# A change to a kernel

A Trainium2 kernel in Tile. Each change is traced through the code before it is run; then its result is given, and at the end why.

## The reference

~~~python
import math
import jax, jax.numpy as jnp
from jax import lax
import numpy as np
D_MODEL = 1024
BATCH = 1
SEQ = 2048
DEPTH = 1
HEAD_DIM = 64
CONV_WIDTH = D_MODEL // 2
CONV_GROUPS = CONV_WIDTH // HEAD_DIM
CONV_K = 3
LRU_WIDTH = D_MODEL
LRU_HEADS = LRU_WIDTH // HEAD_DIM
LRU_CONV_K = 4
LRU_C = 8.0
MIX_WIDTH = CONV_WIDTH + LRU_WIDTH
IN_COLS = 3 * CONV_WIDTH + 2 * LRU_WIDTH
D_FF = 4 * D_MODEL
EPS = 1e-6
kernel_name = "hymba_style_shortconv_rglru_block"
def rmsnorm(x, g):
    xf = x.astype(jnp.float32)
    y = xf * lax.rsqrt(jnp.mean(xf * xf, axis=-1, keepdims=True) + EPS)
    return (y * g.astype(jnp.float32)).astype(x.dtype)
def causal_dwconv(x, w):
    k_len = w.shape[0]
    s = x.shape[1]
    xp = jnp.pad(x, ((0, 0), (k_len - 1, 0), (0, 0)))
    y = w[0] * xp[:, 0:s]
    for k in range(1, k_len):
        y = y + w[k] * xp[:, k:k + s]
    return y
def block_diag_linear(x, w, b):
    bt, s, _ = x.shape
    xh = x.reshape(bt, s, LRU_HEADS, HEAD_DIM)
    y = jnp.einsum('bshi,hij->bshj', xh, w).reshape(bt, s, LRU_WIDTH)
    return y + b
def rg_lru(x, w_a, b_a, w_x, b_x, lam):
    r = jax.nn.sigmoid(block_diag_linear(x, w_a, b_a).astype(jnp.float32))
    i = jax.nn.sigmoid(block_diag_linear(x, w_x, b_x).astype(jnp.float32))
    log_a = -LRU_C * r * jax.nn.softplus(-lam.astype(jnp.float32))
    a = jnp.exp(log_a)
    mult = jnp.sqrt(-jnp.expm1(2.0 * log_a))
    bx = mult * (i * x.astype(jnp.float32))
    def combine(lhs, rhs):
        a1, b1 = lhs
        a2, b2 = rhs
        return a1 * a2, a2 * b1 + b2
    _, h = lax.associative_scan(combine, (a, bx), axis=1)
    return h.astype(x.dtype)
def setup_inputs(seed: int = 0) -> dict:
    key = jax.random.key(seed)
    ks = jax.random.split(key, 20)
    L = DEPTH
    nrm = jax.random.normal
    x = nrm(ks[0], (BATCH, SEQ, D_MODEL), jnp.float32)
    norm_mix_g = 1.0 + 0.02 * nrm(ks[1], (L, D_MODEL), jnp.float32)
    w_in = nrm(ks[2], (L, D_MODEL, IN_COLS), jnp.float32) * D_MODEL ** -0.5
    conv_w = nrm(ks[3], (L, CONV_K, CONV_WIDTH), jnp.float32) * CONV_K ** -0.5
    rnn_conv_w = nrm(ks[4], (L, LRU_CONV_K, LRU_WIDTH), jnp.float32) * LRU_CONV_K ** -0.5
    rnn_conv_b = 0.01 * nrm(ks[5], (L, LRU_WIDTH), jnp.float32)
    w_a = nrm(ks[6], (L, LRU_HEADS, HEAD_DIM, HEAD_DIM), jnp.float32) * HEAD_DIM ** -0.5
    b_a = 0.01 * nrm(ks[7], (L, LRU_WIDTH), jnp.float32)
    w_x = nrm(ks[8], (L, LRU_HEADS, HEAD_DIM, HEAD_DIM), jnp.float32) * HEAD_DIM ** -0.5
    b_x = 0.01 * nrm(ks[9], (L, LRU_WIDTH), jnp.float32)
    a_c = jax.random.uniform(ks[10], (L, LRU_WIDTH), jnp.float32, 0.9, 0.999)
    s = a_c ** (1.0 / LRU_C)
    lru_lambda = jnp.log(s) - jnp.log1p(-s)
    g_norm_conv = 1.0 + 0.02 * nrm(ks[11], (L, CONV_WIDTH), jnp.float32)
    g_norm_rnn = 1.0 + 0.02 * nrm(ks[12], (L, LRU_WIDTH), jnp.float32)
    w_out = nrm(ks[13], (L, MIX_WIDTH, D_MODEL), jnp.float32) * MIX_WIDTH ** -0.5
    norm_mlp_g = 1.0 + 0.02 * nrm(ks[14], (L, D_MODEL), jnp.float32)
    w_mlp_in = nrm(ks[15], (L, D_MODEL, D_FF), jnp.float32) * D_MODEL ** -0.5
    w_mlp_out = nrm(ks[16], (L, D_FF, D_MODEL), jnp.float32) * D_FF ** -0.5
    final_norm_g = 1.0 + 0.02 * nrm(ks[17], (D_MODEL,), jnp.float32)
    return {"x": x, "norm_mix_g": norm_mix_g, "w_in": w_in, "conv_w": conv_w,
            "rnn_conv_w": rnn_conv_w, "rnn_conv_b": rnn_conv_b,
            "w_a": w_a, "b_a": b_a, "w_x": w_x, "b_x": b_x,
            "lru_lambda": lru_lambda, "g_norm_conv": g_norm_conv,
            "g_norm_rnn": g_norm_rnn, "w_out": w_out, "norm_mlp_g": norm_mlp_g,
            "w_mlp_in": w_mlp_in, "w_mlp_out": w_mlp_out,
            "final_norm_g": final_norm_g}
def reference(x, norm_mix_g, w_in, conv_w, rnn_conv_w, rnn_conv_b, w_a, b_a,
              w_x, b_x, lru_lambda, g_norm_conv, g_norm_rnn, w_out,
              norm_mlp_g, w_mlp_in, w_mlp_out, final_norm_g):
    split_pts = [CONV_WIDTH, 2 * CONV_WIDTH, 3 * CONV_WIDTH,
                 3 * CONV_WIDTH + LRU_WIDTH]
    for l in range(DEPTH):
        h = rmsnorm(x, norm_mix_g[l])
        u = jnp.einsum('bsd,dc->bsc', h, w_in[l])
        gate_b, gate_c, v, x_r, g = jnp.split(u, split_pts, axis=-1)
        y_conv = gate_b * causal_dwconv(gate_c * v, conv_w[l])
        xr = causal_dwconv(x_r, rnn_conv_w[l]) + rnn_conv_b[l]
        y_rnn = rg_lru(xr, w_a[l], b_a[l], w_x[l], b_x[l], lru_lambda[l])
        y_rnn = y_rnn * jax.nn.gelu(g)
        y = jnp.concatenate([rmsnorm(y_conv, g_norm_conv[l]),
                             rmsnorm(y_rnn, g_norm_rnn[l])], axis=-1)
        x = x + jnp.einsum('bsc,cd->bsd', y, w_out[l])
        h = rmsnorm(x, norm_mlp_g[l])
        z = jnp.square(jax.nn.relu(jnp.einsum('bsd,df->bsf', h, w_mlp_in[l])))
        x = x + jnp.einsum('bsf,fd->bsd', z, w_mlp_out[l])
    return rmsnorm(x, final_norm_g)
_drawn_inputs = setup_inputs
def setup_inputs(seed=0):
    import zlib
    import numpy as np
    out = dict(_drawn_inputs(seed))
    spreads = {}
    factors = {'b_a': 28.086,
     'b_x': 21.869,
     'g_norm_conv': 82.129,
     'g_norm_rnn': 62.939,
     'norm_mlp_g': 13.776,
     'final_norm_g': 23.358}
    for name, (base, spread) in spreads.items():
        noise = np.random.default_rng([zlib.crc32(name.encode()), seed]).standard_normal(out[name].shape)
        drawn = base * np.exp(spread * noise) if base else spread * noise
        out[name] = __import__('jax').numpy.asarray(drawn.astype(out[name].dtype))
    for name, factor in factors.items():
        out[name] = (out[name] * factor).astype(out[name].dtype)
    return out
~~~

## The kernel

This version passes the check below. Parts that the changes do not touch are left out, as marked.

~~~python
from contextlib import ExitStack, nullcontext
import concourse.bass as bass
import concourse.tile as tile
from concourse import mybir
from concourse._compat import with_exitstack
from concourse.masks import make_identity
F32 = mybir.dt.float32
F32R = mybir.dt.float32r
AF = mybir.ActivationFunctionType
ALU = mybir.AluOpType
MUL, ADD, SUB, MAX = ALU.mult, ALU.add, ALU.subtract, ALU.max
P = 128
SEQ = 2048
D = 1024
KD = D // P
TB = 512
NB = SEQ // TB
NT = TB // P
# ... lines 19 to 21 left out
DFF = 4096
NS = DFF // 512
EPS = 1e-6
# ... lines 25 to 27 left out
AHEAD = 1
# ... lines 29 to 34 left out
ORDER = (1, 2, 6, 5, 7, 3, 4)
# ... lines 36 to 42 left out
ROWS = [
    ("norm_mix_g", 8),
    ("conv_w", 12),
    ("rnn_conv_w", 32),
    ("rnn_conv_b", 8),
    ("b_a", 8),
    ("b_x", 8),
# ... lines 50 to 55 stand in the diff
    ctx: ExitStack,
    tc: tile.TileContext,
# ... lines 58 to 64 stand in the diff
    x_t,
    params,
    gate_w,
    out,
):
    nc = tc.nc
    V = nc.vector
    x = x[0]
    w_out = w_out[0]
    w1 = w_mlp_in
    w2 = w_mlp_out[0]
    outf = out[0]
    cp = ctx.enter_context(tc.tile_pool(name="cp", bufs=1))
# ... lines 78 to 83 left out
    dp = ctx.enter_context(
        tc.tile_pool(name="dp", bufs=2, space=bass.MemoryType.DRAM)
# ... lines 86 to 91 left out
    def temp(name, shape=(P, 2, TB), dt=F32):
        return tp.tile(list(shape), dt, tag="t", name=name)
    def wtile(name, shape=(P, 2, TB), dt=F32):
        return wp.tile(list(shape), dt, tag="w", name=name)
    def psum(name, shape=(P, 2, TB)):
        return psp.tile(list(shape), F32, tag="ps", name=name)
    def wide(name, extra=0):
        return xp.tile([P, 2, 2 * TB + extra], F32, tag="x", name=name)
    def duo(name, shape):
        t = xp.tile([P, 2] + list(shape[1:]), F32, tag="x", name=name)
        return [t[:, 0], t[:, 1]]
# ... lines 103 to 105 left out
    def small(name):
        return sp.tile([P, NT], F32, tag=name, name=name)
    def pair(name):
        return sp.tile([P, 2 * NT], F32, tag=name, name=name)
    def load(dst, src):
        queued[0] = nc.sync.dma_start(dst, src).ins
    def spill(nm, t, queue=None):
        d = dp.tile(list(t.shape), F32, name="d_" + nm)
        (queue or nc.sync).dma_start(d, t)
        return d
# ... lines 116 to 119 left out
    def refill(nm, d, new=None):
        t = (new or temp)(nm, tuple(d.shape))
        nc.sync.dma_start(t, d)
        return t
# ... lines 124 to 129 left out
    units = []
    for n in SEQUENCE:
        f0, c0, f1, c1 = GROUPS[n]
        units.append((f0, halves(w_in, c0), WSHAPE, n))
        units.append((f1, halves(w_in, c1), WSHAPE, n))
# ... lines 135 to 141 stand in the diff
    kept = {}
    rawkept = {}
    cursor = [0]
    def round_off(hi, src, lo):
        nc.scalar.copy(hi, src)
        latest[0] = V.tensor_tensor(lo, src, hi.bitcast(F32), SUB).ins
# ... lines 148 to 156 left out
    def load_unit(u):
        if u < len(units) and u not in raws and u not in splits:
            nm, srcs, shape, _ = units[u]
            tiles = []
            for s in srcs:
                r = wtile("raw", shape)
                load(r, s)
                tiles.append(r)
            raws[u] = tiles
    def split_unit(u):
        if u >= len(units) or u in splits:
            return
        load_unit(u)
        rs = raws.pop(u)
        note_split(u, rs, [split_new(r, wtile, "w") for r in rs])
# ... lines 172 to 183 left out
    def take(nm, ahead=AHEAD):
# ... lines 185 to 210 left out
        ps = psum("ps_" + nm[0])
        for ks in (range(4), range(4, KD)):
# ... lines 213 to 219 left out
        pl = passes(y, w)
        for i, (ys, ws) in enumerate(pl):
# ... lines 222 to 229 left out
    ident = cp.tile([P, P], F32, name="ident")
# ... lines 231 to 234 left out
    xt = {}
    xtt = {}
    def x_rows(b, th, dh):
        r0 = b * TB + th * 256
# ... lines 239 to 242 left out
        for th in ths:
# ... lines 244 to 250 left out
    def x_half(b, t, dh):
        return xt[b, t // 2, dh][:, t % 2, :]
    def gain(src):
        g = temp("gain", (P, D))
        load(g, src[None, :].broadcast_to([P, D]))
        return g
    off = {}
    o = 0
    for nm, n in ROWS:
        off[nm] = o
        o += n
    prm = cp.tile([P, o], F32, name="prm")
    def par(nm, i):
        return prm[:, off[nm] + i : off[nm] + i + 1]
# ... lines 265 to 271 left out
    for k0, k1 in PIECES:
        sl = slice(k0 % 2, k0 % 2 + k1 - k0)
        load(xtt[0, k0 // 2][:, sl], x_t[0, k0 // 2][:, sl])
        sl = slice(k0 % 4, k0 % 4 + k1 - k0)
# ... lines 276 to 280 left out
    def rstd_of(dst, v, n):
        new = small if n <= NT else pair
        a, s, q = (new("rs_%s%d" % (c, n > NT))[:, :n] for c in "asq")
        V.tensor_scalar(a, v, 1.0 / D, EPS, MUL, ADD)
        root = nc.scalar.activation(s, a, AF.Sqrt)
# ... lines 286 to 291 left out
        V.tensor_scalar(q, q, -0.5, 1.5, MUL, ADD)
        V.tensor_mul(dst, s, q)
        return root.ins
    def root_of(dst, a):
        s = small("rs_s")[:, 0:1]
        q = small("rs_q")[:, 0:1]
        nc.scalar.activation(s, a, AF.Sqrt)
        V.reciprocal(s, s)
        V.scalar_tensor_tensor(q, s, a, s, MUL, MUL)
# ... lines 301 to 319 stand in the diff
        V.tensor_add(s2[0], s2[0], s2[1])
        return rstd_of(rs, s2[0], n)
    def diagonal(rs, n):
        diag = temp("diag", (P, 2, n, P), F32R)
        hi = sp.tile([P, n], F32R, tag="rs_hi", name="rs_hi")
        lo = sp.tile([P, n], F32, tag="rs_lo", name="rs_lo")
        V.tensor_copy(hi, rs)
        V.tensor_tensor(lo, rs, hi.bitcast(F32), SUB)
        for i, part in enumerate((hi.bitcast(F32), lo)):
# ... lines 329 to 334 left out
    def spread(rs, n, diag=None, ps=None):
# ... lines 336 to 339 left out
        for i in range(2):
            part = diag[:, i].rearrange("p n q -> p (n q)")
# ... lines 342 to 346 left out
    class Rows:
        def __init__(self, b, rs):
            self.b = b
            self.rs = rs
            self.s2 = [small("s2_%d" % i) for i in range(2)]
            self.raw = {}
        def fetch(self, ns=range(4)):
            for n in ns:
                self.raw[n] = temp("xq")
                load(self.raw[n], x_rows(self.b, n // 2, n % 2))
        def part(self, n):
            th, dh = n // 2, n % 2
            if n not in self.raw:
                self.fetch((n,))
            r = self.raw.pop(n)
            for k in range(2):
                c = 2 * th + k
                nc.scalar.activation(
                    r[:, k], r[:, k], AF.Square, accum_out=self.s2[dh][:, c : c + 1]
                )
        def factors(self):
            return norm_rows(self.s2, NT, self.rs)
# ... lines 369 to 387 left out
        for _ in range(WARM):
# ... lines 389 to 408 left out
        cursor[0] = 2
# ... lines 410 to 427 left out
        nc.scalar.activation(l_u, l_abs, AF.Exp, scale=-1.0)
# ... lines 429 to 447 left out
    class Lru:
        def __init__(self, c, new=temp):
            self.c = c
            self.j = c % 2
            self.new = new
# ... lines 453 to 490 left out
        def scan(self, behind=None, after=None):
# ... lines 492 to 503 left out
            V.scalar_tensor_tensor(v, v, 2.0, v, ADD, MUL)
            if behind:
                with tc.issue_after(last):
                    root = nc.scalar.activation(v, v, AF.Sqrt, scale=-1.0)
            else:
                root = nc.scalar.activation(v, v, AF.Sqrt, scale=-1.0)
            V.tensor_mul(gi, gi, v)
            V.tensor_tensor_scan(v, r, gi, state[:, c, :], MUL, ADD)
# ... lines 512 to 520 stand in the diff
        if acc is None:
            return q
        V.tensor_add(acc, acc, q)
        return acc
# ... lines 525 to 528 left out
    def load_gate(pr, raw=None):
# ... lines 530 to 547 left out
    def conv_short(pr, cv):
# ... lines 549 to 551 left out
        for j in range(2):
            c = c0 + j
            V.tensor_scalar(u[:, j, :], cv[:, j, 0 : 2 * TB], par("conv_w", c), None, MUL)
            for k in range(1, 3):
                V.scalar_tensor_tensor(
                    u[:, j, :],
                    cv[:, j, k : k + 2 * TB],
                    par("conv_w", 4 * k + c),
                    u[:, j, :],
                    MUL,
                    ADD,
# ... lines 563 to 573 stand in the diff
                q = temp("q", (P, 2 * TB))
                self.acc["A"] = add_sq(self.acc["A"], u[:, j, :], q)
                self.ys["A"].append(spill("yA", u[:, j, :], nc.gpsimd))
    class Late:
        def __init__(self, mix, u0, u1, g, gw):
            self.mix, self.u0, self.u1, self.g, self.gw = mix, u0, u1, g, gw
        def gate(self):
            self.u1.gate(self.gw)
        def scan(self, after=None):
            self.mix.out(self.u0, self.g)
            self.u1.scan(after=after)
        def out(self):
            self.mix.out(self.u1, self.g)
    def refill_u(d):
        return refill("u", d, lambda nm, shape: wide(nm))
    class Stats:
        def __init__(self, acc, n, nm):
            self.acc, self.n, self.nm = acc, n, nm
            self.ps = psum("sps", (P, 2 * NT))
        def sums(self, ts):
            for t in ts:
                nc.tensor.matmul(
                    self.ps[:, t : t + 1],
                    self.acc[:, t * P : t * P + P],
                    ones_r[:, 0:1].bitcast(F32),
                    start=True,
                    stop=True,
                )
        def rows(self):
            ss = pair("ys_" + self.nm)
            V.tensor_scalar(ss, self.ps, float(D) / self.n, None, MUL)
            r = pair("yr_" + self.nm)
            rstd_of(r, ss, 2 * NT)
            return [r[:, :NT], r[:, NT:]]
    def stats(acc, n, nm):
        st = Stats(acc, n, nm)
# ... lines 610 to 621 left out
    def fetch_y(ys, pr, blk):
        y = temp("y")
        for j in range(2):
            load(y[:, j, :], ys[2 * pr + j][:, blk * TB : blk * TB + TB])
        return y
    def weight_sums(a11, a12, a21, a22, tt=None):
        tt = V.tensor_tensor
        tt(a11, a11, a21, SUB)
        tt(a21, a21, a22, ADD)
        tt(a22, a22, a11, SUB)
        tt(a12, a12, a22, SUB)
        return {7: a11, 5: a21, 6: a22, 3: a12}
    def keep_sums(n):
        for i, t in weight_sums(*rawkept.pop(n)).items():
            kept[n, i] = spill("wk", t, nc.gpsimd)
    def split_sums(k):
# ... lines 638 to 643 stand in the diff
        nxt = [Rows(2 + k, rs_next[:, k, :]) for k in range(2)]
        us = {}
        R = temp("R")
        R2 = None
        def over(t, blk):
            return t[:, blk : blk + 1, :].broadcast_to([P, 2, TB])
        def both(nm, drain, blks=range(2), w=None):
            w = w or take(nm)
            for blk in blks:
                drain(blk, col_products(nm, w, h[blk]))
            return w
        def around(nm, drain, steps):
            w = both(nm, drain, (0,))
# ... lines 657 to 662 left out
            both(nm, drain, (1,), w)
# ... lines 664 to 667 left out
        for n in SEQUENCE:
            if n < 4:
# ... lines 670 to 733 left out
                if pr:
                    wg = both("g%d" % pr, drain_g, (0,), take("g%d" % pr, 1 + pr // 3))
                u1.conv(xin)
                last = latest[0]
                if pr == 3:
                    keep_sums(n)
                    rA = stats(mix.acc["A"], 512, "A")
# ... lines 741 to 744 left out
                if pr == 3:
                    ysA = conv_operands(fetched)
                if pr:
                    u0.gate(gw)
                    root = u0.scan((lambda: gelu(1)) if pr == 3 else None)
                late = Late(mix, u0, u1, g, gw)
# ... lines 751 to 756 stand in the diff
                if R2 is None:
                    R2 = temp("R2")
                    nc.scalar.activation(R2, R, AF.Square)
                gc = wide("gc")
# ... lines 761 to 780 left out
            else:
                for pr in range(2):
                    u = refill_u(us[pr])
                    around(
                        "b%d" % pr, lambda blk, ps: V.tensor_mul(block(u, blk), ps, block(u, blk)), late
                    )
                    if late:
                        late.out()
# ... lines 789 to 794 stand in the diff
                    late.gate()
                ysA.append(split_y(y, "g_norm_conv", 2))
                late.scan(rounded[0])
            if t == 1:
                late.out()
        return mix, rA, ysA, between
    class In:
        def __init__(self, n):
            self.n = n
            self.ready = {}
        def fetch(self, i):
            self.ready[i] = [wtile("wr", WSHAPE, F32R) for _ in range(2)]
            for t, d in zip(self.ready[i], kept.pop((self.n, i))):
                nc.gpsimd.dma_start(t, d)
        def multiply(self, i, H):
            block_product(self, self.ready.pop(i), i, H, "in")
# ... lines 811 to 823 left out
        pl = passes(w, H[i])
# ... lines 825 to 835 left out
    class InLru(In):
        def drain(self, i):
# ... lines 838 to 860 left out
    class InConv(In):
        def drain(self, i):
# ... lines 863 to 881 left out
    class InGate(In):
        def drain(self, i):
# ... lines 884 to 904 left out
            elif i == 3:
                gated(self.u0, 1, plus(block(self.t, 1), self.w))
            elif i == 4:
                gated(self.u1, 0, self.x)
    def mixers_blocks(H, more):
        G = [InLru(n) for n in range(4)] + [InConv(n) for n in (4, 5)] + [InGate(6)]
        two = SEQUENCE[:2]
        seq = [(n, i) for n in two for i in ORDER[:2]]
# ... lines 913 to 919 stand in the diff
                p.units[1].conv(p.xin)
            elif k == 1:
                p.units[0].scan()
            elif k == 2:
                p.units[1].gate(p.gw)
                mix.out(p.units[0], p.g)
            elif k == 3:
# ... lines 927 to 930 left out
        for n in range(len(seq)):
# ... lines 932 to 940 left out
            G[s].drain(i)
# ... lines 942 to 974 left out
    class Up:
        def __init__(self, s):
            self.s = s
            self.ready = {}
            self.out = {}
        def load(self, fs=range(2)):
            for f in fs:
                pair = duo("w1", WSHAPE)
                for h in range(2):
                    load(pair[h], w1[self.s, f, h])
                if f == 0:
                    self.a11, self.a12 = pair
                else:
                    self.a21, self.a22 = pair
        def sums(self, i):
            tt = V.tensor_tensor
            if i == 6:
                self.s3 = wtile("s3", WSHAPE)
                tt(self.s3, self.a11, self.a21, SUB)
                tt(self.a21, self.a21, self.a22, ADD)
                self.s2 = self.a11
                tt(self.s2, self.a21, self.a11, SUB)
            if i == 3:
                tt(self.a12, self.a12, self.s2, SUB)
        def prepare(self, i):
            src = {1: "a11", 2: "a12", 6: "s2", 5: "a21", 7: "s3", 3: "a12", 4: "a22"}[i]
            self.ready[i] = split_new(getattr(self, src), wtile, "w")
        def multiply(self, i, H):
            block_product(self, self.ready.pop(i), i, H, "up")
        def drain(self, i, Z):
# ... lines 1005 to 1048 left out
    def w2_quarters(a):
        v = w2[512 * a : 512 * a + 512, :].rearrange("(f j p) (e n) -> f e p j n", p=P, f=2, e=2)
        return {11: v[0, 0], 21: v[1, 0], 12: v[0, 1], 22: v[1, 1]}
    W2 = {}
    W2raw = []
    def w2_load(job):
        a, p = job // 2, job % 2
        v = w2[512 * a : 512 * a + 512, :].rearrange("(f j p) n -> j p f n", p=P, f=2)[p]
        W2raw[:] = [wtile("w2", (P, D)) for _ in range(2)]
# ... lines 1058 to 1065 stand in the diff
        tt(b12, b12, b11, SUB)
        tt(b11, b11, b22, ADD)
# ... lines 1068 to 1098 stand in the diff
                elif i == 2:
                    self.y = ps
                else:
                    self.v = ps
            ps = {2: "y", 5: "v", 3: "v"}.get(i, "x")
            ps = getattr(self, ps)
            pl = passes(z, w)
            for t in ts:
                for p in range(2):
                    for n, (zs, ws) in enumerate(pl):
                        nc.tensor.matmul(
                            ps[t // 2][:, t % 2, :],
# ... lines 1111 to 1138 stand in the diff
            nc.scalar.activation(sq, x_half(b, t, i), AF.Square, accum_out=ss[:, i : i + 1])
    def finish_tile(b, t, gfin):
        rs = small("rs")[:, 0:1]
        ss = small("ss")
        finish_squares(b, t, ss, range(2))
        V.tensor_add(ss[:, 0:1], ss[:, 0:1], ss[:, 1:2])
        rstd_of(rs, ss[:, 0:1], 1)
        r0 = b * TB + t * P
        for i, sl in enumerate(HALF):
            xv = x_half(b, t, i)
            V.scalar_tensor_tensor(xv, xv, rs, gfin[:, sl], MUL, MUL)
            nc.gpsimd.dma_start(outf[r0 : r0 + P, sl], xv)
    def end_tile(b, t, gfin, ss, final):
        rs = small("rs")[:, 0:1]
# ... lines 1153 to 1155 left out
        r0 = b * TB + t * P
# ... lines 1157 to 1168 left out
    def add_rows(b, t, po, r):
        for dh in range(2):
            xv = x_half(b, t, dh)
            V.scalar_tensor_tensor(xv, po[:, dh], r[b % 2][:, t : t + 1], xv, MUL, ADD)
    def w_out_conv(b, ys, ws, r, between):
        for t in range(NT):
            po = psum("po")
            for pr in range(2):
                for j in range(2):
                    mm_rows(po, ys[pr], ws[pr], j, t, pr == 0 and j == 0, pr == 1 and j == 1)
            add_rows(b, t, po, r)
            between(t)
    class OutRows:
        def __init__(self, b, ys, prs):
            self.b = b
            self.ys = ys
            self.prs = prs
            self.po = [None] * NT
            self.y = {}
            self.raw = {}
        def fetch(self, n):
            self.raw[n] = fetch_y(self.ys, self.prs[n], self.b % 2)
        def split(self, n):
            self.y[n] = split_y(self.raw.pop(n), "g_norm_rnn", 2 * self.prs[n])
        def multiply(self, n, t, w):
            if n == 0:
# ... lines 1195 to 1223 stand in the diff
        def __init__(self):
            self.H = {}
        def set(self, i, hi, lo):
            self.H[i] = (hi, lo)
        def first_two(self, i, src):
            if i not in self.H:
                w = hp.tile([P, 2, 4, TB], F32R, tag="h", name="H%d" % i)
                self.w = w
                self.set(i, lambda k: w[:, 0, k], lambda k: w[:, 1, k])
                self.q = 0
            q = self.q
            ks = slice(2 * q, 2 * q + 2)
            round_off(self.w[:, 0, ks], src, self.w[:, 1, ks])
            self.q += 1
# ... lines 1238 to 1245 left out
        def put(self, hl, src, sl=slice(None)):
# ... lines 1247 to 1258 left out
    keep_x = {}
    for b in range(0, NB, 2):
        more = b + 2 < NB
        if b == 0:
            mix, rA, ysA, between = mixers_plain(h)
        else:
            with tc.manual_schedule(engines={nc.tensor.engine}):
                mix, rA, ysA, between = mixers_blocks(ops.H, finish_operands)
        ops = Operands()
        ups = [Up(s) for s in range(NS)]
        with tc.manual_schedule(engines={nc.tensor.engine}):
            load_x(b)
            ahead = 0 if b else 1
            ws = [take("oA0", ahead), take("oA1", ahead)]
            nextA = []
            def during(t):
                if t == 0:
                    nextA[:] = [fetch_y(mix.ys["A"], q, 1) for q in range(2)]
                    if not b:
                        ysA.append(split_y(nextA[0], "g_norm_conv", 0))
                between(t, nextA[1])
                if t == 0 and b:
                    ysA.extend(conv_operands(nextA))
# ... lines 1282 to 1351 stand in the diff
                V.tensor_tensor(t1, raw1[q][:, :, sl], t1, SUB)
                V.tensor_tensor(t2[q][:, :, sl], raw1[2 + q][:, :, sl], t1, SUB)
                V.tensor_tensor(raw0[2 + q][:, :, sl], raw0[2 + q][:, :, sl], t2[q][:, :, sl], SUB)
            if t == 0:
                his[6], his[5] = ops.begin(6), ops.begin(5)
            ops.put(his[6], t2, sl)
            ops.put(his[5], raw0[:2], sl)
        with tc.manual_schedule(engines={nc.tensor.engine}):
            Z = {}
            seq = [(s, i) for s in range(3) for i in ORDER[:2]]
# ... lines 1362 to 1371 stand in the diff
                    ups[s].prepare(i)
                    if i in (3, 4) and s + 2 < NS:
                        if s:
                            ups[s + 2].load((i - 3,))
                        else:
                            ups[i - 2].load((1,))
                m = n + SUMS1
                if 0 <= m < len(seq):
# ... lines 1380 to 1386 left out
                s, i = seq[n]
                ups[s].multiply(i, ops.H)
                if s == NS - 1 and i in (5, 7, 3, 4):
                    down.fetch(*dseq[(5, 7, 3, 4).index(i)], Z)
                if s == NS - 1 and i == 3:
                    down.prepare(*dseq[1], temp)
                ups[s].drain(i, Z)
                if more and 6 < n < 54 and n % 3 == 1:
# ... lines 1395 to 1405 stand in the diff
                if n == 5:
                    ops.put(ops.begin(3), raw1[2:])
                if n == 6:
                    ops.put(ops.begin(4), raw0[2:])
                if s == NS - 1 and i == 3:
                    down.prepare(*dseq[0])
            R = None
            for n in range(len(dseq) - (0 if more else 2)):
# ... lines 1414 to 1421 left out
                if a == NS - 1:
                    down.drain(i)
                if a == 2 and i in (1, 6, 5, 4):
                    bb, dh = {1: (b, 0), 6: (b, 1), 5: (b + 1, 1), 4: (b + 1, 0)}[i]
# ... lines 1426 to 1471 left out
        if not more:
# ... lines 1473 to 1475 left out
            ):
                done = None
                for t in order:
                    for i, a in dseq[-2:]:
                        down.multiply(i, a, (t,))
# ... lines 1481 to 1487 stand in the diff
                    done = end_tile(b + 1, t, gfin, ends[t], t == order[-1])
                for part in done:
                    part()
        if more:
            finish(b + 1)
            ops = ops2
            def finish_operands(n):
                if n == 0:
                    ops.put(ops.begin(7), r1[:2])
                if n == 1:
                    ops.put(ops.begin(3), r1[2:])
                if n == 2:
                    ops.put(ops.begin(4), r0[2:])
# ... lines 1501 to 1507 stand in the diff
    import numpy as _np
    a = {n: _np.asarray(inputs[n]) for n in _INS}
    a["x_t"] = a["x"][0].reshape(NB, TB, 4, 2, P).transpose(0, 2, 4, 3, 1)
    a["w_in"] = a["w_in"][0].reshape(2, 4, P, -1, 256).transpose(3, 0, 2, 1, 4)
    a["w_mlp_in"] = a["w_mlp_in"][0].reshape(2, 4, P, NS, 2, 256).transpose(3, 4, 0, 2, 1, 5)
    rows = {n: a[n].reshape(-1, P) for n, _ in ROWS}
    rows["b_x"] = _np.roll(rows["b_x"], 64, axis=1)
    a["params"] = _np.concatenate([rows[n] for n, _ in ROWS]).T
# ... lines 1516 to 1523 left out
def kernel(**inputs):
# ... lines 1525 to 1532 left out
    for name in _ARGS:
        a = _np.ascontiguousarray(laid[name])
        arrays[f"in_{name}_dram"] = a
        args.append(nc.dram_tensor(f"in_{name}_dram", a.shape, _mybir.dt.from_np(a.dtype), kind="ExternalInput").ap())
    for i, (shape, dtype) in enumerate(_OUTS):
        dt = _mybir.dt.from_np(_np.dtype(dtype))
        args.append(nc.dram_tensor(f"out_{i}_dram", shape, dt, kind="ExternalOutput").ap())
# ... lines 1540 to 1543 left out
~~~

## The check

Each version is built for the chip and then run in the instruction-level simulator with its race detector on. The run must end, and the outputs must be finite and agree with the reference within bounds. A version can fail by a data race, a semaphore race, a deadlock, NaN or inf, wrong values, a read of memory that it has not written, or a refusal by the build. The simulator fills memory that was never written with NaN and refuses most reads of bytes that still belong to an earlier tile. Tile gives a tile its slot at its first write; tiles of one tag take their slots in the order in which the code first writes them, while other ready work may be reordered; a deadlock over slots is found when the kernel is built.

## Change 1, to the kernel above

~~~diff
--- before.py
+++ after.py
@@ -50,6 +50,7 @@
     ("lru_lambda", 8),
     ("g_norm_conv", 4),
     ("g_norm_rnn", 8),
+    ("norm_mlp_g", 8),
 ]
 @with_exitstack
 def block_kernel(
@@ -58,7 +59,6 @@
     x,
     w_in,
     w_out,
-    norm_mlp_g,
     w_mlp_in,
     w_mlp_out,
     final_norm_g,
@@ -135,7 +135,7 @@
     for b in range(0, NB, 2):
         for pr in range(2):
             units.append(("oA%d" % pr, rows_of(w_out, 256 * pr), (P, 1, D), None))
-        for pr in (0, 1, 2, 3, 0, 1):
+        for pr in () if b else (0, 1, 2, 3, 0, 1):
             units.append(("oB%d" % pr, rows_of(w_out, 512 + 256 * pr), (P, 1, D), None))
     raws = {}
     splits = {}
@@ -301,19 +301,6 @@
         V.tensor_scalar(q, q, -0.5, 1.5, MUL, ADD)
         V.tensor_mul(dst, s, q)
     HALF = [slice(0, 512), slice(512, D)]
-    def norm_tile(b, t, g):
-        ss = small("ss")
-        rs = small("rs")[:, 0:1]
-        xs = temp("xs")
-        for i in range(2):
-            nc.scalar.activation(
-                xs[:, i, :], x_half(b, t, i), AF.Square, accum_out=ss[:, i : i + 1]
-            )
-        V.tensor_add(ss[:, 0:1], ss[:, 0:1], ss[:, 1:2])
-        root = rstd_of(rs, ss[:, 0:1], 1)
-        for i, sl in enumerate(HALF):
-            V.scalar_tensor_tensor(xs[:, i, :], x_half(b, t, i), rs, g[:, sl], MUL, MUL)
-        return xs, root
     def norm_rows(s2, n, rs=None):
         if rs is None:
             rs = small("rs_x")[:, :n]
@@ -512,9 +499,11 @@
             nc.gpsimd.tensor_copy(state[:, c, :], v[:, 2 * TB - 1 : 2 * TB])
             self.v, self.y = v, gi
             return root.ins
-        def out(self, g, acc):
+        def out(self, g, acc, scaled):
             V.tensor_mul(self.y, self.v, g[:, self.j, :])
             acc = add_sq(acc, self.y, self.v)
+            if scaled:
+                nc.scalar.activation(self.y, self.y, AF.Copy, scale=par("g_norm_rnn", self.c))
             return spill("y", self.y, nc.scalar), acc
     def add_sq(acc, y, q):
         nc.scalar.activation(q, y, AF.Square)
@@ -563,11 +552,12 @@
                 )
         return u
     class Mix:
-        def __init__(self):
+        def __init__(self, scaled=False):
+            self.scaled = scaled
             self.acc = {"A": None, "B": None}
             self.ys = {"A": [], "B": []}
         def out(self, u, g):
-            y, self.acc["B"] = u.out(g, self.acc["B"])
+            y, self.acc["B"] = u.out(g, self.acc["B"], self.scaled)
             self.ys["B"].append(y)
         def conv(self, u):
             for j in range(2):
@@ -638,6 +628,18 @@
         key = (SEQUENCE[k // 4], (7, 5, 6, 3)[k % 4])
         t = refill("wk", kept[key])
         kept[key] = [spill_r("ws", r, nc.gpsimd) for r in split_new(t, temp, "w")]
+    WO = {}
+    def out_rows(pr, j):
+        r0 = 512 + 256 * pr + P * j
+        return w_out[r0 : r0 + P, :]
+    def out_load(job):
+        a, j = job // 2, job % 2
+        ts = [temp("wo", (P, D)) for _ in range(2)]
+        for f in range(2):
+            load(ts[f], out_rows(a + 2 * f, j))
+        return ts
+    def out_sums(job, ts):
+        quarter_sums(WO, job // 2, job % 2, ts)
     def mixers_plain(h):
         mix = Mix()
         late = None
@@ -751,6 +753,8 @@
                 if pr < 3:
                     with tc.issue_after(last), tc.issue_after(split_kept):
                         keep_sums(n)
+                if pr == 1:
+                    out_sums(1, out_load(1))
                 continue
             if n < 6:
                 pr = n - 4
@@ -789,6 +793,8 @@
                         late = None
                     mix.conv(u)
             keep_sums(n)
+            job = {4: 0, 5: 2, 6: 3}[n]
+            out_sums(job, out_load(job))
         def between(t, y):
             if t == 0:
                 with tc.issue_after(root):
@@ -913,7 +919,7 @@
         seq += [(n, i) for n in two for i in ORDER[2:]]
         seq += [(n, i) for n in SEQUENCE[2:] for i in ORDER]
         behind = {b: a for a, b in zip(SEQUENCE, SEQUENCE[1:]) if a < 4}
-        mix = Mix()
+        mix = Mix(True)
         def step(p, k):
             if k == 0:
                 p.units[0].gate(p.gw)
@@ -1058,8 +1064,8 @@
         for f in range(2):
             load(W2raw[f], v[:, f])
     def w2_sums(job):
-        a, p = job // 2, job % 2
-        ts = W2raw
+        quarter_sums(W2, job // 2, job % 2, W2raw)
+    def quarter_sums(kept, a, p, ts):
         tt = V.tensor_tensor
         b11, b21, b12, b22 = (t[:, e * TB : e * TB + TB] for e in range(2) for t in ts)
         tt(b22, b22, b12, SUB)
@@ -1068,31 +1074,28 @@
         tt(b21, b21, b11, SUB)
         for i, t in ((7, b22), (5, b12), (6, b11), (4, b21)):
             if p == 0:
-                W2[a, i] = dp.tile([P, 2, TB], F32, name="d_w2")
-            nc.gpsimd.dma_start(W2[a, i][:, p], t)
-    class Down:
-        def __init__(self, b):
+                kept[a, i] = dp.tile([P, 2, TB], F32, name="d_w2")
+            nc.gpsimd.dma_start(kept[a, i][:, p], t)
+    class Pairs:
+        def __init__(self, b, n):
             self.b = b
+            self.n = n
             self.z = {}
             self.w = {}
             self.ready = {}
-        def fetch(self, i, a, Z):
-            self.z[i, a] = refill("z", Z[a, i])
-            if a % 2 == 0:
-                self.w[i, a], self.w[i, a + 1] = duo("w2", (P, 2, TB))
-            t = self.w[i, a]
-            if i in (1, 2, 3):
-                load(t, w2_quarters(a)[{1: 11, 2: 21, 3: 22}[i]])
-            else:
-                load(t, W2[a, i])
-        def prepare(self, i, a, new=wtile):
+            self.seq = [(i, a) for i in ORDER for a in range(n)]
+        def split(self, i, a, new=wtile):
             self.ready[i, a] = (
                 split_new(self.z.pop((i, a)), new, "z"),
                 split_new(self.w.pop((i, a)), new, "w"),
             )
+        def weight(self, i, a, src):
+            if a % 2 == 0:
+                self.w[i, a], self.w[i, a + 1] = duo("w2", (P, 2, TB))
+            load(self.w[i, a], src)
         def multiply(self, i, a, ts=range(NT)):
             z, w = self.ready[i, a]
-            if a == 0 and i in (1, 2, 5):
+            if a == 0 and i in (1, 2, 5) and ts[0] == 0:
                 ps = [psum("dn") for _ in range(2)]
                 if i == 1:
                     self.x = ps
@@ -1111,28 +1114,83 @@
                             zs[:, p, t * P : (t + 1) * P],
                             ws[:, p, :],
                             start=i in (1, 2, 5) and a == 0 and p == 0 and n == 0,
-                            stop=a == NS - 1 and p == 1 and n == len(pl) - 1,
+                            stop=a == self.n - 1 and p == 1 and n == len(pl) - 1,
                             skip_group_check=i not in (1, 2, 5),
                         )
-        def drain(self, i):
-            b = self.b
-            def add(b, dh, ps):
-                for th in range(2):
-                    V.tensor_add(xt[b, th, dh], ps[th], xt[b, th, dh])
-            if i == 1:
-                add(b, 0, self.x)
-            elif i == 2:
-                add(b, 0, self.y)
-            elif i == 6:
-                add(b, 1, self.x)
-            elif i == 5:
-                add(b + 1, 1, self.v)
-            elif i == 7:
-                add(b + 1, 1, self.x)
-            elif i == 3:
-                add(b, 1, self.v)
-            elif i == 4:
-                add(b + 1, 0, self.x)
+        def add(self, k, dh, ps, t):
+            xv = x_half(self.b + k, t, dh)
+            V.scalar_tensor_tensor(
+                xv, ps[t // 2][:, t % 2], self.r[k][:, t : t + 1], xv, MUL, ADD
+            )
+        def drain(self, i, ts=range(NT)):
+            k, dh, ps = {
+                1: (0, 0, "x"),
+                2: (0, 0, "y"),
+                6: (0, 1, "x"),
+                5: (1, 1, "v"),
+                7: (1, 1, "x"),
+                3: (0, 1, "v"),
+                4: (1, 0, "x"),
+            }[i]
+            for t in ts:
+                self.add(k, dh, getattr(self, ps), t)
+    class Down(Pairs):
+        def __init__(self, b):
+            super().__init__(b, NS)
+        def fetch(self, i, a, Z):
+            self.z[i, a] = refill("z", Z[a, i])
+            if i in (1, 2, 3):
+                self.weight(i, a, w2_quarters(a)[{1: 11, 2: 21, 3: 22}[i]])
+            else:
+                self.weight(i, a, W2[a, i])
+        def prepare(self, i, a, new=wtile):
+            self.split(i, a, new)
+    class Rnn(Pairs):
+        def __init__(self, b, ys):
+            super().__init__(b, 2)
+            self.ys = ys
+            self.q = {}
+        def fetch(self, i, a):
+            for f, k in {1: [(0, 0)], 2: [(1, 0)], 6: [(0, 1), (1, 1)], 4: [(1, 1)]}.get(i, ()):
+                self.q[f, k, a] = fetch_y(self.ys, a + 2 * f, k)
+            if i in (1, 2, 3):
+                f, e = {1: (0, 0), 2: (1, 0), 3: (1, 1)}[i]
+                r0 = 512 + 256 * (a + 2 * f)
+                v = w_out[r0 : r0 + 256, e * TB : e * TB + TB]
+                self.weight(i, a, v.rearrange("(j p) n -> p j n", p=P))
+            else:
+                self.weight(i, a, WO[a, i])
+        def prepare(self, i, a):
+            q = {(f, k): self.q.get((f, k, a)) for f in range(2) for k in range(2)}
+            tt = V.tensor_tensor
+            if i == 6:
+                tt(q[1, 1], q[0, 1], q[1, 1], ADD)
+                tt(q[0, 1], q[0, 0], q[0, 1], SUB)
+                tt(q[0, 0], q[1, 1], q[0, 0], SUB)
+            if i == 3:
+                tt(q[1, 0], q[1, 0], q[0, 0], SUB)
+            f, k = {1: (0, 0), 2: (1, 0), 6: (0, 0), 5: (1, 1), 7: (0, 1), 3: (1, 0), 4: (1, 1)}[i]
+            self.z[i, a] = q[f, k]
+            self.split(i, a)
+    class Squares:
+        def __init__(self, b):
+            self.b = b
+            self.ss = [small("s2_%d" % i) for i in range(2)]
+        def part(self, t, dhs=range(2)):
+            for i in dhs:
+                sq = temp("sq", (P, TB))
+                nc.scalar.activation(
+                    sq, x_half(self.b, t, i), AF.Square, accum_out=self.ss[i][:, t : t + 1]
+                )
+        def factors(self):
+            r = small("r2")
+            V.tensor_add(self.ss[0], self.ss[0], self.ss[1])
+            V.tensor_scalar(self.ss[0], self.ss[0], 1.0 / D, EPS, MUL, ADD)
+            V.reciprocal(r, self.ss[0])
+            return r
+    def keep_rows(b, th):
+        for dh in range(2):
+            keep_x[b, th, dh] = spill("x2", xt[b, th, dh], nc.gpsimd)
     def finish_squares(b, t, ss, dhs):
         for i in dhs:
             sq = temp("sq", (P, TB))
@@ -1195,29 +1253,33 @@
                 self.po[t] = psum("po")
             for j in range(2):
                 mm_rows(self.po[t], self.y[n], w, j, t, n == 0 and j == 0, n == 3 and j == 1)
-        def end(self, ws, r, after):
-            b = self.b
-            gmlp = gain(norm_mlp_g[0])
-            xs = []
+        def end(self, ws, r, sq, after):
             for t in range(NT):
                 for n in (2, 3):
                     self.multiply(n, t, ws[n - 2])
-                add_rows(b, t, self.po[t], r)
-                x_n, root = norm_tile(b, t, gmlp)
-                xs.append(x_n)
+                add_rows(self.b, t, self.po[t], r)
+                sq.part(t)
                 if t % 2:
-                    for dh in range(2):
-                        keep_x[b, t // 2, dh] = spill("x2", xt[b, t // 2, dh], nc.gpsimd)
-                if t > 1:
-                    with tc.issue_after(root):
-                        after(t - 2, xs[t - 2])
-            return xs
-    def turn(xs, t, r):
+                    keep_rows(self.b, t // 2)
+                if t:
+                    after(t - 1)
+    def turn(b, t, r):
         ps = psum("tps", (P, KD, P))
         for k in range(KD):
-            nc.tensor.transpose(ps[:, k, :], xs[:, k // 4, k % 4 * P : (k % 4 + 1) * P], ident)
+            xv = x_half(b, t, k // 4)
+            nc.tensor.transpose(ps[:, k, :], xv[:, k % 4 * P : (k % 4 + 1) * P], ident)
+        sl = slice(t * P, (t + 1) * P)
         for q in range(4):
-            nc.scalar.copy(r[q][:, :, t * P : (t + 1) * P], ps[:, 2 * q : 2 * q + 2, :])
+            ks = slice(2 * q, 2 * q + 2)
+            if q % 2:
+                c = off["norm_mlp_g"]
+                g = prm[:, c + 2 * q : c + 2 * q + 2]
+                V.tensor_mul(r[q][:, :, sl], ps[:, ks, :], g[:, :, None].broadcast_to([P, 2, P]))
+            else:
+                for k in (2 * q, 2 * q + 1):
+                    nc.scalar.activation(
+                        r[q][:, k % 2, sl], ps[:, k, :], AF.Copy, scale=par("norm_mlp_g", k)
+                    )
     def conv_operands(ys):
         return [split_y(y, "g_norm_conv", 2 * pr) for pr, y in enumerate(ys)]
     class Operands:
@@ -1282,70 +1344,101 @@
                 if t == 2:
                     load_unit(cursor[0])
             w_out_conv(b, ysA[:2], ws, rA, during)
-            rows = [OutRows(b, mix.ys["B"], (0, 1, 2, 3)), OutRows(b + 1, mix.ys["B"], (2, 3, 0, 1))]
             load_x(b + 1)
-            def during(t):
-                if t == 0:
-                    split_unit(cursor[0])
-                    rows[0].fetch(0)
-                if t == 1:
-                    load_unit(cursor[0] + 1)
-                    rows[0].fetch(1)
-                if t == 2:
-                    rows[0].split(0)
-            w_out_conv(b + 1, ysA[2:], ws, rA, during)
-            for n in range(2):
-                w = take("oB%d" % n, 1)
-                rows[0].fetch(2 + n)
-                if n:
-                    rows[0].split(1)
-                for t in range(NT):
-                    rows[0].multiply(n, t, w)
-                    if n == 0 and t == 1:
+            sqs = [Squares(b + k) for k in range(2)]
+            if b:
+                rnn = Rnn(b, mix.ys["B"])
+                def during(t):
+                    rnn.fetch(*rnn.seq[t])
+                    if t > 1:
+                        rnn.prepare(*rnn.seq[t - 2])
+                w_out_conv(b + 1, ysA[2:], ws, rA, during)
+                for n in range(12):
+                    if n + 4 < 14:
+                        rnn.fetch(*rnn.seq[n + 4])
+                    rnn.prepare(*rnn.seq[n + 2])
+                    i, a = rnn.seq[n]
+                    rnn.multiply(i, a)
+                    if n == 0:
                         st = Stats(mix.acc["B"], D, "B")
-                        st.sums(range(NT))
-                    if n == 0 and t == 2:
-                        st.sums(range(NT, 2 * NT))
-                    if n == 0 and t == 2:
-                        rB = st.rows()
-            for n in (2, 3):
-                rows[0].split(n)
-            ws = [take("oB2", 1), take("oB3", 0)]
-            for n in range(2):
-                rows[1].fetch(n)
-            rows[1].split(0)
-            xs = rows[0].end(ws, rB, lambda t, xs: None)
-            rows[1].split(1)
-            raw0 = [temp("raw0") for _ in range(4)]
-            load_unit(cursor[0])
-            rows[1].multiply(0, 0, ws[0])
-            rows[1].multiply(0, 1, ws[0])
-            turn(xs[0], 0, raw0)
-            rows[1].multiply(1, 0, ws[1])
-            turn(xs[1], 1, raw0)
-            rows[1].fetch(2)
-            split_unit(cursor[0])
-            load_unit(cursor[0] + 1)
-            rows[1].multiply(1, 1, ws[1])
-            for t in (2, 3):
-                turn(xs[t], t, raw0)
-                rows[1].multiply(0, t, ws[0])
-            rows[1].fetch(3)
-            for t in (2, 3):
-                rows[1].multiply(1, t, ws[1])
-            ws = [take("oB%d" % n, 0) for n in range(2)]
-            for n in (2, 3):
-                rows[1].split(n)
-            for i in (1, 2):
-                for q in range(2):
-                    ops.first_two(i, raw0[2 * i - 2 + q])
+                        st.sums(range(2 * NT))
+                        rnn.r = st.rows()
+                    if a:
+                        rnn.drain(i)
+                        if i in (2, 7, 3):
+                            k, dh = {2: (0, 0), 7: (1, 1), 3: (0, 1)}[i]
+                            for t in range(NT):
+                                sqs[k].part(t, (dh,))
+                raw0 = [temp("raw0") for _ in range(4)]
+                for th in range(2):
+                    keep_rows(b, th)
+            else:
+                rows = [OutRows(k, mix.ys["B"], ps) for k, ps in enumerate(((0, 1, 2, 3), (2, 3, 0, 1)))]
+                def during(t):
+                    if t == 0:
+                        split_unit(cursor[0])
+                        rows[0].fetch(0)
+                    if t == 1:
+                        load_unit(cursor[0] + 1)
+                        rows[0].fetch(1)
+                    if t == 2:
+                        rows[0].split(0)
+                w_out_conv(b + 1, ysA[2:], ws, rA, during)
+                for n in range(2):
+                    w = take("oB%d" % n, 1)
+                    rows[0].fetch(2 + n)
+                    if n:
+                        rows[0].split(1)
+                    for t in range(NT):
+                        rows[0].multiply(n, t, w)
+                        if n == 0 and t == 1:
+                            st = Stats(mix.acc["B"], D, "B")
+                            st.sums(range(NT))
+                        if n == 0 and t == 2:
+                            st.sums(range(NT, 2 * NT))
+                        if n == 0 and t == 2:
+                            rB = st.rows()
+                for n in (2, 3):
+                    rows[0].split(n)
+                ws = [take("oB2", 1), take("oB3", 0)]
+                for n in range(2):
+                    rows[1].fetch(n)
+                rows[1].split(0)
+                rows[0].end(ws, rB, sqs[0], lambda t: None)
+                rows[1].split(1)
+                raw0 = [temp("raw0") for _ in range(4)]
+                load_unit(cursor[0])
+                rows[1].multiply(0, 0, ws[0])
+                rows[1].multiply(0, 1, ws[0])
+                turn(b, 0, raw0)
+                rows[1].multiply(1, 0, ws[1])
+                turn(b, 1, raw0)
+                rows[1].fetch(2)
+                split_unit(cursor[0])
+                load_unit(cursor[0] + 1)
+                rows[1].multiply(1, 1, ws[1])
+                for t in (2, 3):
+                    turn(b, t, raw0)
+                    rows[1].multiply(0, t, ws[0])
+                rows[1].fetch(3)
+                for t in (2, 3):
+                    rows[1].multiply(1, t, ws[1])
+                ws = [take("oB%d" % n, 0) for n in range(2)]
+                for n in (2, 3):
+                    rows[1].split(n)
+            def first_operands():
+                for i in (1, 2):
+                    for q in range(2):
+                        ops.first_two(i, raw0[2 * i - 2 + q])
+            if not b:
+                first_operands()
             with tc.issue_after(queued[0]):
                 ups[0].load((0,))
         raw1 = [temp("raw1") for _ in range(4)]
         t2 = [wtile("T2") for _ in range(2)]
         his = {}
-        def rest(t, xs):
-            turn(xs, t, raw1)
+        def rest(t):
+            turn(b + 1, t, raw1)
             sl = slice(t * P, (t + 1) * P)
             for q in range(2):
                 t1 = raw0[q][:, :, sl]
@@ -1362,10 +1455,25 @@
             seq += [(s, i) for s in range(3) for i in ORDER[2:]]
             seq += [(s, i) for s in range(3, NS) for i in ORDER]
             down = Down(b)
-            dseq = [(i, a) for i in ORDER for a in range(NS)]
+            dseq = down.seq
             for n in range(-LEAD1, len(seq)):
                 if n == 0:
-                    xs = rows[1].end(ws, rB, rest)[2:]
+                    if b:
+                        for c in range(8):
+                            a, t = c // 4, c % 4
+                            rnn.multiply(4, a, (t,))
+                            if a:
+                                rnn.drain(4, (t,))
+                            if c < 4:
+                                turn(b, c, raw0)
+                            if c == 3:
+                                first_operands()
+                        for t in range(NT):
+                            sqs[1].part(t, (0,))
+                        for th in range(2):
+                            keep_rows(b + 1, th)
+                    else:
+                        rows[1].end(ws, rB, sqs[1], rest)
                 m = n + LEAD1
                 if m < len(seq):
                     s, i = seq[m]
@@ -1395,11 +1503,11 @@
                     w2_load((n + 1) // 3 - 2)
                 if more and n > 7 and n % 3 == 2:
                     w2_sums(n // 3 - 2)
-                if n == 0:
-                    rest(2, xs[0])
-                if n == 1:
-                    rest(3, xs[1])
-                if n == 3:
+                if n in ((0, 1, 2, 3) if b else (0,)):
+                    rest(n if b else 3)
+                if n == 8:
+                    down.r = [q.factors() for q in sqs]
+                if n == (4 if b else 3):
                     for q in range(2):
                         V.tensor_tensor(raw1[q], raw1[2 + q], raw1[q], SUB)
                     ops.put(ops.begin(7), raw1[:2])
@@ -1481,7 +1589,7 @@
                     if done:
                         done[0]()
                     xv = x_half(b + 1, t, 0)
-                    V.tensor_add(xv, down.x[t // 2][:, t % 2], xv)
+                    down.drain(4, (t,))
                     finish_squares(b + 1, t, ends[t], (0,))
                     if done:
                         done[1]()
@@ -1501,7 +1609,7 @@
 _INS = ["x", "norm_mix_g", "w_in", "conv_w", "rnn_conv_w", "rnn_conv_b", "w_a", "b_a",
         "w_x", "b_x", "lru_lambda", "g_norm_conv", "g_norm_rnn", "w_out", "norm_mlp_g",
         "w_mlp_in", "w_mlp_out", "final_norm_g"]
-_ARGS = ["x", "w_in", "w_out", "norm_mlp_g", "w_mlp_in", "w_mlp_out", "final_norm_g",
+_ARGS = ["x", "w_in", "w_out", "w_mlp_in", "w_mlp_out", "final_norm_g",
          "x_t", "params", "gate_w"]
 _OUTS = [((1, 2048, 1024), "float32")]
 def _lay_out(inputs):
~~~

### Trace

1. Diff in order, no judgement.
 - `ROWS` gains `norm_mlp_g` (8 columns of `prm`); the argument leaves the signature and `_ARGS`.
 - Units: the six `oB` units disappear for b=2.
 - `norm_tile` goes.
 - `Lru.out` gets `scaled`, and `Mix(True)` is used in `mixers_blocks`.
 - `out_load`/`out_sums` write `WO` (DRAM) from `mixers_plain`, through tag "t".
 - `quarter_sums` is factored out.
 - `Pairs`, `Down` and `Rnn` share the seven-product scheme; drains scale by `self.r`.
 - `Squares` uses `s2_0`, `s2_1` and `r2`; `keep_rows` spills.
 - `turn` reads `xt` and applies the gain.
 - The b=2 branch uses `Rnn`; `rest` moves to n=0..3; `down.r` is set at n==8; the tail uses `down.drain(4, (t,))`.

2. Arguments. `_ARGS` is now x, w_in, w_out, w_mlp_in, w_mlp_out, final_norm_g, x_t, params, gate_w, the order of the new signature. `a[n].reshape(-1, P)` for `norm_mlp_g` gives 8 rows, so column k holds channels 128k..128k+127. In `turn`, chunk k is half k//4, columns k%4*P, which is channel 128k. `g = prm[:, c + 2 * q : c + 2 * q + 2]` and `par("norm_mlp_g", k)` agree with that.

3. Is leaving out the row factor valid? With row factor s, relu(s·u)² = s²·relu(u)², since s>0. `factors` computes ss0+ss1, times 1/D plus EPS, then the reciprocal, which is s². Each drain multiplies a whole PSUM row by `self.r[k][:, t : t + 1]`, with k the output block. Every contribution to an output row is scaled with that row's factor, and the products are linear in unscaled z. The algebra holds.

4. Are `Rnn`'s products right? Take A11=q[0,0], A12=q[1,0], A21=q[0,1], A22=q[1,1], keyed (f,k).
 - At i=6: q11=A21+A22, q01=A11-A21, q00=q11-A11.
 - At i=3: q10=A12-q00.
 - Weights from `quarter_sums`: b22=B22-B12 (7), b12=B12-B11 (5), b11=B11+b22 (6), b21=B21-b11 (4).
 - Outputs: (0,0)=P1+P2; (0,1)=(P1+P6)+(P5+P3); (1,1)=P5+(P1+P6+P7); (1,0)=P1+P6+P7+P4.
 - Expanding (1,0): P1+P6+P7=A11B11+S2T2+S3T3, and A22(B21-T2) completes A21B11+A22B21. This is the Winograd form, matching the dictionary in `drain`.

5. Timing of the `q` tiles. `during` fetches indices 0..3 and prepares 0,1. Trip n=0 fetches 4 and prepares 2. Trip n=2 fetches 6 and prepares 4 (i=6, a=0), whose q01 and q11 were fetched at n=0. Trip n=5 prepares 7 (i=5, a=1), the last use of the sum in q11. Trip n=8 fetches 12, which rebinds q[1,1,0] to a new tile, and prepares 10 (i=3, a=0), which needs only q10 and q00. Trip 9 fetches 13; trip 11 prepares 13. Index 12 is multiplied only in the c loop. Does the i=1 split destroy q00 before i=6? `Up.prepare` splits `a11` at i=1 through the same `split_new` and `sums(6)` reads `a11` afterwards, so the source survives.

6. Who writes `WO`? `kept[a, i]` is created only when p==0. Jobs are 0 at group 4, 1 at pr==1, 2 at group 5, 3 at group 6. Job 1 (a=0, p=1) needs job 0 first. `SEQUENCE` is left out. The conv statistics at pr==3 require group 6 earlier, and the dictionary fits 0,4,1,5,2,6,3, but the printed lines do not settle it. Job 2 precedes job 3 if 5 comes before 6, which `us` filled by the n<6 groups and refilled at 6 implies. Layout: `out_rows(a+2f, j)` lands in `[:, p]` with p=j, matching `"(j p) n -> p j n"` and `fetch_y(self.ys, a + 2 * f, k)`.

7. Gain of the rnn half at b=2. `add_sq(acc, self.y, self.v)` squares y first; then y is scaled in place by channel `self.c`, then spilled. The norm therefore excludes the gain and the value includes it. At b=0 `Mix()` leaves it off and `OutRows.split` applies `g_norm_rnn`. No double use.

8. PSUM. A `dn` tile is [P,2,512] fp32, 2 banks. x takes 2 tiles (4 banks); `sps` takes one slot at n=0; y takes two at i=2 and frees them after its drain; v takes two at i=5 and frees them after i=3's drain. The `turn` tiles in the c loop then have the remaining 4 banks beside x. Start flags: only i in (1,2,5), a=0, p=0, first pass, one per bank. A bank holds one t, so a start clears no neighbour. With ts=(t,), i is 4 and nothing is allocated. `stop` at a==n-1 with n=2 closes i=1 before its drain.

9. `turn` reads `ps` by ScalarE (q 0,2) and VectorE (q 1,3). q 0 and 1 share bank 0. The Trainium skill's PSUM page says two readers in one bank × quadrant collide, but the automatic same-bank dependency within a tile orders them. The VectorE multiply has one PSUM input and one SBUF input, legal.

10. Is xt complete before it is used? Block b's halves end with i=2 and i=3, and index 11 is (3,1), so `turn(b, c, raw0)` and `keep_rows(b, th)` follow. `first_operands()` runs at c==3, after all four turns. Block b+1 finishes at c=7; its squares of half 0, spill and `rest(0..3)` follow. Half 1 was squared at i=7. All 16 `Squares` columns per block pair are written before n==8.

11. Operand order. For b=2, `rest(3)` runs at n=3, `begin(7)` at n=4, 3 at n=5, 4 at n=6. The sequence has (s,1),(s,2) for n=0..5, then (0,6) at 6, (0,5) at 7, (0,7) at 8. For b=0, `after(t - 1)` covers rest 0..2 and n=0 does rest 3, before `begin(7)` at 3.

12. Slots. Tag "t" holds at most eight q tiles, then `sq`. q11 frees at `prepare(5)`, which asks for no "t" slot, so a waiting `sq` gets one. raw0 plus raw1 already need eight. Pool depths and where `xt` lives are left out, so a total cannot be formed. `s2_*` and `r2` need two live tiles each; the depth of `sp` is also left out, though `ends[t]` carries half-1 sums for several t at once in tag-like small tiles, hinting at more than one. For b=2 the unit helpers past the end return at `u < len(units)`.

13. Tail. `down.drain(4, (t,))` adds scaled x into `x_half(b+1, t, 0)`, then the square of half 0 follows; the other products were drained in the loop. `down.r` exists from n==8, before any down drain.

14. Weighing. No printed line gives a certain fault. The riskiest new access is the b=2 read of `WO` and of the rebound q[1,1] tiles; step 5 closes the latter, and the p==0 creation rests on the hidden group order, which appears consistent. Remaining risk is a slot deadlock in pools of unseen depth, then `WO` order. A pass is forecast.

Verdict before the run: it passes the check (chance of passing: 75 in 100).

### Result

The version passed the check.

## Why change 1 passed

A near version produced NaN or inf:

~~~text
NonfiniteError: d_w2_989 has 65536 nan elements, 50%
~~~

From that version to this one:

~~~diff
--- before.py
+++ after.py
@@ -754,4 +754,6 @@
                     with tc.issue_after(last), tc.issue_after(split_kept):
                         keep_sums(n)
+                if pr == 1:
+                    out_sums(1, out_load(1))
                 continue
             if n < 6:
@@ -792,7 +794,6 @@
                     mix.conv(u)
             keep_sums(n)
-            if n >= 4 or n == 1:
-                job = {4: 0, 1: 1, 5: 2, 6: 3}[n]
-                out_sums(job, out_load(job))
+            job = {4: 0, 5: 2, 6: 3}[n]
+            out_sums(job, out_load(job))
         def between(t, y):
             if t == 0:
~~~

The new DRAM tiles `WO[a, i]` are each filled by two calls. `quarter_sums` creates the tile only under `if p == 0:`, then writes `kept[a, i][:, p]`. Job 1 is `job // 2` = 0 and `job % 2` = 1, so it alone writes `[:, 1]` of `WO[0, i]`.

In `mixers_plain` the branch `if n < 4:` ends in `continue`. The near version put job 1 after it, under `if n >= 4 or n == 1:`. That point is never reached with n == 1, so only jobs 0, 2 and 3 ran.

A `d_w2` tile is `[P, 2, TB]`, that is 128·2·512 = 131072 elements. One p half is 65536, exactly the message's "65536 nan elements, 50%". `W2` tiles share the name `d_w2` and the message names no key, but the lines that differ change only the calls that fill `WO`, so the tile is a `WO[0, i]`.

The passing version calls `out_sums(1, out_load(1))` under `if pr == 1:`, ahead of `continue`. Both halves are then written before `Rnn.fetch` loads `WO[a, i]` in the b = 2 pass. The rule comes from the code (control flow) plus the simulator's NaN fill of unwritten memory. No run on a chip is shown.

The trace in hindsight. The forecast was right. Step 6 decided it: it asked who writes `WO` and placed "1 at pr==1", with the tile created only when p==0. It did not name the `continue` that makes this placement matter, so the near fault was approached and not stated. The pass settles step 6's doubt that group 4 precedes the trip with pr == 1: otherwise `kept[a, i]` would have been missing for job 1. It also settles, for the build and simulator, step 12's doubt over slots. Step 6 (order of `SEQUENCE`), step 12 (pool depths, the hint from `ends[t]`) and step 13 (the drains of the tail) rested on left-out lines.

To carry over. When a buffer is filled in parts by numbered jobs spread over a loop's branches, list every job and check that its call is reachable past each `continue`, and that the part which creates the buffer runs first.
